# A change to a kernel

A Trainium2 kernel in raw Bass. Each change is traced through the code before it is run; then its result is given, and at the end why.

## The inputs

From the reference program:

~~~python
D_MODEL = 1024
BATCH = 1
SEQ = 256
DEPTH = 2
HEAD_DIM = 64
NORM_EPS = 1e-6
A_HEADS = 8
A_WIDTH = A_HEADS * HEAD_DIM
A_PATTERNS = ((128, 1), (512, 4), (2048, 16))
A_ROT_DIMS = HEAD_DIM // 4
A_ROPE_THETA = 500000.0
B_Q_HEADS = 8
B_KV_HEADS = 2
B_Q_WIDTH = B_Q_HEADS * HEAD_DIM
B_KV_WIDTH = B_KV_HEADS * HEAD_DIM
B_ROPE_THETA = 10000.0
GRID_W = 64
Q_BLOCK = 128
IN_SPLITS = (A_WIDTH, A_WIDTH, A_WIDTH, B_Q_WIDTH, B_KV_WIDTH, B_KV_WIDTH, D_MODEL, D_MODEL)
IN_COLS = sum(IN_SPLITS)
IN_OFFSETS = tuple(int(v) for v in np.cumsum(IN_SPLITS)[:-1])
N_EXPERTS = 32
N_GROUPS = 4
EXPERTS_PER_GROUP = N_EXPERTS // N_GROUPS
TOP_K = 2
D_FF_EXPERT = D_MODEL // 2
MOE_BLOCK = 256
kernel_name = "hybrid_dilated_gqa_grouped_moe_block"
_drawn_inputs = setup_inputs
def setup_inputs(seed: int = 0) -> dict:
    key = jax.random.key(seed)
    ks = jax.random.split(key, 18)
    def nrm(k, shape, scale):
        return jax.random.normal(k, shape, jnp.float32) * scale
    return {
        "x": nrm(ks[0], (BATCH, SEQ, D_MODEL), 1.0),
        "c": nrm(ks[1], (BATCH, D_MODEL), 1.0),
        "w_ada": nrm(ks[2], (DEPTH, D_MODEL, 6 * D_MODEL), 0.5 * D_MODEL ** -0.5),
        "b_ada": nrm(ks[3], (DEPTH, 6 * D_MODEL), 0.02),
        "g_mix": 1.0 + nrm(ks[4], (DEPTH, D_MODEL), 0.02),
        "w_in": nrm(ks[5], (DEPTH, D_MODEL, IN_COLS), D_MODEL ** -0.5),
        "qn_a": 1.0 + nrm(ks[6], (DEPTH, HEAD_DIM), 0.02),
        "kn_a": 1.0 + nrm(ks[7], (DEPTH, HEAD_DIM), 0.02),
        "qn_b": 1.0 + nrm(ks[8], (DEPTH, HEAD_DIM), 0.02),
        "kn_b": 1.0 + nrm(ks[9], (DEPTH, HEAD_DIM), 0.02),
        "w_pa": nrm(ks[10], (DEPTH, A_WIDTH, D_MODEL), A_WIDTH ** -0.5),
        "w_pb": nrm(ks[11], (DEPTH, B_Q_WIDTH, D_MODEL), B_Q_WIDTH ** -0.5),
        "w_out": nrm(ks[12], (DEPTH, D_MODEL, D_MODEL), D_MODEL ** -0.5),
        "g_ffn": 1.0 + nrm(ks[13], (DEPTH, D_MODEL), 0.02),
        "w_router": nrm(ks[14], (D_MODEL, N_EXPERTS), D_MODEL ** -0.5),
        "w_gate": nrm(ks[15], (DEPTH, N_EXPERTS, D_MODEL, D_FF_EXPERT), D_MODEL ** -0.5),
        "w_up": nrm(ks[16], (DEPTH, N_EXPERTS, D_MODEL, D_FF_EXPERT), D_MODEL ** -0.5),
        "w_down": nrm(ks[17], (DEPTH, N_EXPERTS, D_FF_EXPERT, D_MODEL), D_FF_EXPERT ** -0.5),
    }
def setup_inputs(seed=0):
    import zlib
    import numpy as np
    out = dict(_drawn_inputs(seed))
    spreads = {}
    factors = {'g_mix': 5.549, 'qn_a': 8.0, 'kn_a': 5.848, 'qn_b': 8.0, 'kn_b': 5.854}
    for name, (base, spread) in spreads.items():
        noise = np.random.default_rng([zlib.crc32(name.encode()), seed]).standard_normal(out[name].shape)
        drawn = base * np.exp(spread * noise) if base else spread * noise
        out[name] = jnp.asarray(drawn.astype(out[name].dtype))
    for name, factor in factors.items():
        out[name] = (out[name] * factor).astype(out[name].dtype)
    return out
~~~

## The kernel

This version passes the check below. Parts that the changes do not touch are left out, as marked.

~~~python
from contextlib import ExitStack
import numpy as np
import concourse.bass as bass
from concourse import mybir
ALU = mybir.AluOpType
ACT = mybir.ActivationFunctionType
AX = mybir.AxisListType
F32 = mybir.dt.float32
I32 = mybir.dt.int32
P = 128
D = 1024
T = 256
DEPTH = 2
DC = D // P
TT = T // P
E = 64
HA = 8
KVB = 2
NH = 2 * HA
AW = HA * E
IN_COLS = 3 * AW + AW + 2 * KVB * E + 2 * D
NE = 32
NG = 4
EG = NE // NG
FF = D // 2
FC = FF // P
W = 64
NBLK = T // W
SLOTS = 2 * T
SPAD = SLOTS + W
EPS = 1e-6
QSCALE = E ** -0.5
MASKED = -1e37
RSQRT_MAGIC = 1597463007.0
SCRATCH = 512
WARM = (24, 38, 8)
RING = 6
RW = 4096
C_ID, C_ONE, C_UP, C_MASK = 0, 128, 256, 384
C_COSA, C_SINA = 896, 928
C_COSB, C_SINB = 960, 1088
C_IOTA, C_DESC = 1216, 1728
NCONST = 1736
def constants():
    k = np.zeros((P, NCONST), np.float32)
    k[:, C_ID:C_ID + P] = np.eye(P)
    k[:, C_ONE:C_ONE + P] = 1.0
    k[:, C_UP:C_UP + P] = np.triu(np.ones((P, P)), 1)
# ... lines 49 to 52 left out
    def rotary(pos, half, theta):
        freq = np.float32(theta) ** (-np.arange(half, dtype=np.float32) / np.float32(half))
        ang = (pos.astype(np.float32)[:, None] * freq.astype(np.float32)).astype(np.float32).astype(np.float64)
        cos, sin = np.cos(ang), np.sin(ang)
        return np.concatenate([cos, cos], 1), np.concatenate([-sin, sin], 1)
# ... lines 58 to 71 left out
ADA = [(l, jp, cp) for l in range(DEPTH) for jp in range(3) for cp in range(4)]
Z_KINDS = ["qa", "ka", "kb", "qb", "va"]
ZN = [(k, t) for k in Z_KINDS for t in range(TT)]
QN = [(k, t) for k in ("qa", "ka", "kb", "qb") for t in range(TT)]
ADA_BATCHES = len(ADA) // 4
Z_COLS = {"qa": (0, 512), "ka": (512, 512), "va": (1024, 512), "qb": (1536, 512), "kb": (2048, 256)}
GATE_COL = IN_COLS - 2 * D
AFTER_Z = {0: range(4, 8), 1: range(16, 20)}
IN_HEADS = {0: range(8, 16), 1: range(20, 24)}
BATCHES = {0: range(1, 4), 1: range(4, 6)}
def z_filler(l, n):
    return [AFTER_Z[l][n - 1]] if n else []
def filler(l, h):
    return [("gate", h)] + ([("ada", IN_HEADS[l][h // 2])] if h % 2 and h // 2 < len(IN_HEADS[l]) else [])
def weight_items():
    items = [("ada", n) for n in range(4)]
    for l in range(DEPTH):
        for n, k in enumerate(Z_KINDS):
            items += [("z", l, k)] + [("ada", a) for a in z_filler(l, n)]
        for h in range(NH):
            for f in filler(l, h):
                if f[0] == "ada":
                    items.append(f)
                elif f[1] % 4 == 0:
                    items.append(("gate", l, f[1] // 4))
        items += [("pa", l), ("pb", l), ("out", l, 0), ("out", l, 1)]
        for e in range(NE + 1):
            items += [(w, l, e) for w in ("wg", "wu") if e < NE and e != 2]
            items += [("wd", l, e - 1)] if e else []
    return items
def rows_taken(l, h):
    if h < 0:
        return [BATCHES[l][0]]
    return [f[1] // 4 for f in filler(l, h) if f[0] == "ada" and f[1] % 4 == 3]
# ... lines 106 to 136 left out
NBANK = 7
def plan_banks():
    place, before, owner, full = {}, {}, [None] * NBANK, [0] * NBANK
# ... lines 140 to 152 left out
        before[g] = [owner[b]] if owner[b] is not None else []
# ... lines 154 to 157 left out
def build(nc, x, c, w_ada, b_ada, g_mix, w_in, qn_a, kn_a, qn_b, kn_b, w_pa, w_pb, w_out, g_ffn,
          w_router, w_gate, w_up, w_down, const, out, overflow_at=W):
    place, before = plan_banks()
    items = weight_items()
    index = {it: n for n, it in enumerate(items)}
    ctx = ExitStack()
    with ctx:
        def sb(name, shape, dt=F32):
            return ctx.enter_context(nc.sbuf_tensor(name, shape, dt))
        def sem(name):
            return ctx.enter_context(nc.semaphore(name))
        ring = sb("ring", [P, RING, RW])
# ... lines 170 to 178 left out
        cond = sb("cond", [P, DC])
# ... lines 180 to 194 left out
        WORK = 19712
        work = sb("work", [P, WORK])
        at = [0]
        def part(n):
            a = work[:, at[0]:at[0] + n]
            at[0] += n
            assert at[0] <= WORK
            return a
# ... lines 203 to 237 left out
        ones = con[:, C_ONE:C_ONE + P]
# ... lines 239 to 241 left out
        bank = [ctx.enter_context(nc.psum_tensor(f"bank{b}", [P, 512], F32)) for b in range(8)]
        ada_ps = bank[7]
        def ps(g):
            return bank[place[g][0]]
        landed = [sem(f"weights_landed{s}") for s in range(RING)]
        s_third = [sem("third_gate_landed"), sem("third_up_landed")]
        full = [sem(f"bank_full{b}") for b in range(NBANK)]
        s_in = [sem(f"input_landed{n}") for n in range(12)]
        s_xT = sem("xT_chunk_ready")
        s_cexp = sem("cond_tanh")
        s_cond = sem("cond_ready")
        s_ada = sem("ada_item_used")
        s_c32 = sem("cond_copies_ready")
        s_arow = sem("ada_rows_copied")
        s_acol = sem("ada_columns_landed")
        s_kz = sem("key_zeros_ready")
        s_wz = sem("router_zeros_ready")
        s_mod = sem("mod_ready")
        s_sq = sem("squares_ready")
        s_ms = sem("mean_square_taken")
        s_diag = sem("rstd_diag_ready")
        s_hn = sem("h_normed")
        s_h = sem("h_ready")
        s_z = sem("z_copied")
        s_zq = sem("qk_roped")
        s_qT = sem("qkT_ready")
# ... lines 268 to 315 left out
        XC = [s_xsa, s_xsv]
# ... lines 317 to 367 left out
        def bank_wait(pe, g):
            for o in before[g]:
                for s, v in released(o):
                    pe.wait_ge(s, v)
        def full_wait(eng, g):
            b, v = place[g]
            eng.wait_ge(full[b], v)
        def full_inc(ins, g):
            ins.then_inc(full[place[g][0]], 1)
        def used(it):
# ... lines 378 to 382 left out
                return {"wg": s_gd, "wu": s_ud, "wd": s_yd}[k], NE * l + it[2] + 1
            if k == "out" and it[2] == 0:
                return s_out0, l + 1
            g = {"z": lambda: ("Z", l, it[2], TT - 1), "gate": lambda: ("G", l, 2 * it[2] + 1),
                 "pa": lambda: ("PA", l, 3), "pb": lambda: ("PB", l, 3), "out": lambda: ("OUT", l, 3)}[k]()
            b, v = place[g]
            return full[b], v
        def slot_of(it):
            return index[it] % RING
        def weights_wait(eng, it):
            n = index[it]
            eng.wait_ge(landed[n % RING], 16 * (n // RING + 1))
        def rows_8p(w):
            return w.rearrange("(p c) n -> p c n", p=P)
        def rows_128c(w):
            return w.rearrange("(c p) n -> p c n", p=P)
        def expert_src(k, l, e):
            w = {"wg": w_gate, "wu": w_up, "wd": w_down}[k][l]
            w = w[e] if isinstance(e, int) else w[bass.ds(e, 1)].rearrange("a r n -> (a r) n")
            return rows_128c(w) if k == "wd" else rows_8p(w)
        def load(eng, it):
            k = it[0]
            s = slot_of(it)
            buf = ring[:, s, :]
            if k == "ada":
# ... lines 408 to 442 left out
        IN_X, IN_CON, IN_C, IN_B, IN_G, IN_TAB, IN_QK, IN_WR = 0, 1, 2, 3, 4, 6, 7, 11
        block = ctx.enter_context(nc.Block())
        @block.sync
        def _(sp):
            def stream(n):
                if n >= RING:
                    sp.wait_ge(*used(items[n - RING]))
                load(sp, items[n])
# ... lines 451 to 453 left out
            for l in range(DEPTH):
                first = index[("wg", l, 0)]
                while n < first + 6:
                    stream(n)
                    n += 1
                full_wait(sp, ("S", l, NH - 1))
                sp.dma_start(third_gate.rearrange("p (c n) -> p c n", c=DC), expert_src("wg", l, 2)).then_inc(s_third[0], 16)
                if l:
# ... lines 462 to 507 left out
                def tokens(e, j, steady):
                    if steady:
                        pool.wait_ge(s_ud, e + (NE * l - 1))
                    first = pool.value_load(tables[l][0:1, bass.ds(e, 1)] if steady else tables[l][0:1, e:e + 1],
                                            min_val=0, max_val=SLOTS)
                    pool.tensor_copy(xblk[:, j], xs[:, :, bass.ds(first, W)]).then_inc(s_xb, 1)
# ... lines 514 to 527 left out
        def _(act):
# ... lines 529 to 531 left out
            act.wait_ge(s_in[IN_C], 16)
            act.activation(cond[:, :], c_sb[:, :], ACT.Tanh, scale=0.5).then_inc(s_cexp, 1)
            for q in range(4):
                full_wait(act, ("XT", q))
                act.activation(xT[:, 2 * q:2 * q + 2, :], ps(("XT", q))[:, :].rearrange("p (c t) -> p c t", c=2),
                               ACT.Copy).then_inc(s_xT, 1)
            def ada_columns(b):
                l, jp = ADA[4 * b][:2]
                act.wait_ge(s_arow, b + 1)
                for q in range(4):
                    act.dma_start(modraw[64 * (q % 2):64 * (q % 2) + 64, l, 2 * jp + q // 2, :],
                                  adarow[32 * q:32 * q + 1, :].rearrange("a (p c) -> a p c", c=DC)).then_inc(s_acol, 16)
            def squares(l, w):
                for cc in range(DC):
                    if w:
                        act.wait_ge(s_x1, 8 * l + cc + 1)
                    elif l:
                        act.wait_ge(s_x2, 8 * (l - 1) + cc + 1)
                    elif cc == 0:
                        act.wait_ge(s_xT, 4)
                    act.activation(hT[:, cc, :], xT[:, cc, :], ACT.Square).then_inc(s_sq, 1)
            def modulate(l, w):
                act.wait_ge(s_mod, 3 * l + 2 * w + 1)
                for cc in range(DC):
                    act.wait_ge(s_hn, DC * (2 * l + w) + cc + 1)
                    act.activation(hT[:, cc, :], hT[:, cc, :], ACT.Identity, bias=mod[:, l, 3 * w, cc:cc + 1],
                                   scale=mscale[:, l, w, cc:cc + 1]).then_inc(s_h, 1)
            def z_out(l, n):
                k, t = ZN[n]
                g = ("Z", l, k, t)
                full_wait(act, g)
                if k == "va":
                    act.activation(va[:, t, :], ps(g)[:, :], ACT.Copy).then_inc(s_z, 1)
                    return
                q = 8 * l + QN.index((k, t))
                if q >= 2:
                    act.wait_ge(s_zq, q - 1)
                m = 128 if k == "kb" else 512
                if k == "kb":
                    act.activation(vb[:, t, :], ps(g)[:, 128:256], ACT.Copy)
                act.activation(zsq[:, q % 2, 0:m], ps(g)[:, 0:m], ACT.Square)
                act.activation(zraw[:, q % 2, 0:m], ps(g)[:, 0:m], ACT.Copy).then_inc(s_z, 1)
            def qT_out(l, k, t):
                g = ("QT", l, k, t)
                n = 2 if k == "kb" else 4
                full_wait(act, g)
                src = ps(g)[:, 0:n * P].rearrange("p (c t) -> p c t", c=n)
                cols = slice(t * P, (t + 1) * P)
                if k in ("qa", "qb"):
                    act.activation(qT[k][:, :, cols], src, ACT.Copy).then_inc(s_qT, 1)
                else:
                    act.wait_ge(s_kz, l + 1)
                    act.activation(kT[k][0:64, :, 0, cols], src[0:64], ACT.Copy)
                    act.activation(kT[k][64:128, :, 1, cols], src[64:128], ACT.Copy).then_inc(s_qT, 1)
            def exps(l, h):
                b = h % 2
                act.wait_ge(s_nm, NH * l + h + 1)
                if h >= 2:
                    full_wait(act, ("PT", l, h - 2))
                for t in range(TT):
                    src = sm[:, b, t, :] if h < HA else ps(("S", l, h))[:, t * T:(t + 1) * T]
                    ins = act.activation(pr[:, b, t, :], src, ACT.Exp, bias=nmax[:, b, t:t + 1], scale=QSCALE,
                                         accum_out=den[:, b, t:t + 1])
                ins.then_inc(s_exp, 1)
            def pT_out(l, h):
                g = ("PT", l, h)
                full_wait(act, g)
                if h >= 2 and (h - 2) % 4 >= 2:
                    full_wait(act, ("O", l, (h - 2) // 4))
                elif h >= 2:
                    act.wait_ge(s_pv, 4 * l + (h - 2) // 4 + 1)
                act.activation(pT[:, h % 2], ps(g)[:, :].rearrange("p (s t) -> p s t", s=TT), ACT.Copy).then_inc(s_pT, 1)
            def gates(l, p):
                g = ("G", l, p)
                full_wait(act, g)
                act.activation(gth[:, p // 4, 2 * (p % 4):2 * (p % 4) + 2, :],
                               ps(g)[:, :].rearrange("p (c t) -> p c t", c=2), ACT.Tanh, scale=0.5).then_inc(s_g, 1)
            def yT_out(l, q):
                g = ("O", l, q)
                full_wait(act, g)
                act.activation(yT[:, q // 2, 2 * (q % 2):2 * (q % 2) + 2, :],
                               ps(g)[:, :].rearrange("p (c t) -> p c t", c=2), ACT.Copy).then_inc(s_yT, 1)
            for l in range(DEPTH):
                squares(l, 0)
                modulate(l, 0)
                for n, k in enumerate(Z_KINDS):
                    for t in range(TT):
                        z_out(l, n * TT + t)
                    if n:
                        for t in range(TT):
                            qT_out(l, Z_KINDS[n - 1], t)
                for h in range(NH + 1):
                    if h < NH:
                        exps(l, h)
                    if h >= 1:
                        pT_out(l, h - 1)
                    if h < NH:
                        for f in filler(l, h):
                            if f[0] == "gate" and f[1] % 2 == 1:
                                gates(l, f[1] // 2)
                    for b in rows_taken(l, h - 1):
                        ada_columns(b)
                    if h >= 4 and h % 4 == 0:
                        yT_out(l, h // 4 - 1)
                squares(l, 1)
                modulate(l, 1)
                act.wait_ge(s_rmax, l + 1)
                for t in range(TT):
                    ins = act.activation(rt[:, 0, t * NE:(t + 1) * NE], ps(("RT", l))[:, t * P:t * P + NE], ACT.Exp,
                                         bias=rt[:, 1, t:t + 1], scale=1.0, accum_out=rt[:, 2, t:t + 1])
                ins.then_inc(s_rexp, 1)
                for q in range(4):
                    g = ("H2", l, q)
                    full_wait(act, g)
                    act.activation(h2[:, q // 2, 4 * (q % 2):4 * (q % 2) + 4, :],
                                   ps(g)[:, :].rearrange("p (c n) -> p c n", c=4), ACT.Copy).then_inc(s_h2, 1)
                for cc in range(0, DC, 2):
                    g = ("XS", l, cc)
                    full_wait(act, g)
                    act.activation(xs[:, cc, 0:SLOTS], ps(g)[:, :], ACT.Copy).then_inc(s_xsa, 1)
                for q in range(2):
                    g = ("WT", l, q)
                    full_wait(act, g)
                    act.activation(wT[:, 2 * q:2 * q + 2, :], ps(g)[:, :].rearrange("p (s t) -> p s t", s=2),
                                   ACT.Copy).then_inc(s_wT, 1)
                act.wait_ge(s_tab, l + 1)
                def tanh_gate(e, j, s_done, s_tanh):
                    act.wait_ge(s_done, e + 1)
                    act.activation(th[:, j], bank[j][:, 0:256], ACT.Tanh, scale=0.5).then_inc(s_tanh, 1)
                def hidden_T(e, j, s_done, s_ready):
                    act.wait_ge(s_done, e + 1)
                    act.activation(hx[:, j], bank[2 + j][:, 0:256], ACT.Copy).then_inc(s_ready, 1)
                def store(row, e, j, s_done, s_stored, bias=0):
                    first = act.value_load(row, min_val=0, max_val=SLOTS)
                    act.wait_ge(s_done, e + 1)
                    act.wait_ge(s_stored, e + bias)
                    act.activation(ys[:, :, bass.ds(first, W)].rearrange("p (j u) s -> p u j s", j=2),
                                   bank[6 + j][:, :].rearrange("p (u j s) -> p u j s", u=4, j=2),
                                   ACT.Copy).then_inc(s_stored, 1)
                def row(e):
                    return tables[l][0:1, e:e + 1] if isinstance(e, int) else tables[l][0:1, bass.ds(e, 1)]
                def step(e, j):
                    n = e + NE * l
                    if not isinstance(e, int) or e < NE:
                        tanh_gate(n, j, s_ud, s_th)
                    if not isinstance(e, int) or e >= 2:
                        store(row(e - 2), n - 2, j, s_yt, s_ys)
                    if not isinstance(e, int) or e < NE:
                        hidden_T(n, j, s_hd, s_hx)
# ... lines 681 to 699 left out
                for q in range(0, 8, 2):
                    g = ("YS", l, q)
                    full_wait(act, g)
                    act.activation(yd[:, q // 2, 0:512], ps(g)[:, :], ACT.Copy).then_inc(s_yea, 1)
            for q in range(0, 4, 2):
                g = ("FIN", q)
                full_wait(act, g)
                act.activation(fin[:, q // 2, :, 4 * (q % 2):4 * (q % 2) + 4].rearrange("p n c -> p c n"),
                               ps(g)[:, :].rearrange("p (c n) -> p c n", c=4), ACT.Copy).then_inc(s_fin, 1)
            for t in range(TT):
                act.wait_ge(s_fin, t + 1)
# ... lines 711 to 714 left out
        def _(dve):
            steps = [0]
            def link(ins):
                steps[0] += 1
                ins.then_inc(s_link, 1)
                dve.wait_ge(s_link, steps[0])
            def inv_sqrt(n):
                v, y, nh, t = nw[:, 0, 0:n], rstd[:, 0:n], nw[:, 1, 0:n], nw[:, 2, 0:n]
                link(dve.tensor_scalar(t.bitcast(I32), v.bitcast(I32), 1, None, ALU.logical_shift_right))
                link(dve.tensor_scalar(y.bitcast(I32), t.bitcast(I32), -1.0, RSQRT_MAGIC, ALU.mult, ALU.add))
                dve.tensor_scalar(nh, v, -0.5, None, ALU.mult)
                for _ in range(3):
                    link(dve.tensor_tensor(t, y, y, ALU.mult))
                    link(dve.tensor_tensor(t, t, nh, ALU.mult))
                    link(dve.scalar_tensor_tensor(y, t, 1.5, y, ALU.add, ALU.mult))
            dve.wait_ge(s_in[IN_C], 16)
            dve.wait_ge(s_cexp, 1)
            link(dve.scalar_tensor_tensor(cond[:, :], cond[:, :], 1.0, c_sb[:, :], ALU.add, ALU.mult))
            dve.tensor_scalar(cond[:, :], cond[:, :], 0.5, None, ALU.mult).then_inc(s_cond, 1)
            dve.wait_ge(s_cond, 1)
            dve.tensor_copy(cond32[:, :, :], cond[:, :].unsqueeze(2).to_broadcast([P, DC, 32])).then_inc(s_c32, 1)
            def take_rows(b):
                dve.wait_ge(s_ada, 4 * (b + 1))
                if b >= 2:
                    dve.wait_ge(s_acol, 64 * (b - 1))
                if b == 1:
                    full_wait(dve, ("AC",))
                dve.tensor_copy(adarow[:, :], ada_ps[:, :]).then_inc(s_arow, 1)
            def take_mod(b):
                l, jp = ADA[4 * b][:2]
                dve.wait_ge(s_in[IN_B], 16)
                if b == 0:
                    full_wait(dve, ("AC",))
                    raw = ps(("AC",))[:, 0:2 * DC].rearrange("p (c j) -> p j c", j=2)
                else:
                    dve.wait_ge(s_acol, 64 * b)
                    raw = modraw[:, l, 2 * jp:2 * jp + 2, :]
                ins = dve.tensor_tensor(mod[:, l, 2 * jp:2 * jp + 2, :], raw, b_sb[:, l, 2 * jp:2 * jp + 2, :], ALU.add)
                link(ins)
                if jp == 1:
                    ins = dve.tensor_scalar(ghalf[:, l], mod[:, l, 2], 0.5, None, ALU.mult)
                else:
                    w = jp // 2
                    dve.wait_ge(s_in[IN_G + w], 16)
                    ins = dve.scalar_tensor_tensor(mscale[:, l, w], mod[:, l, 3 * w + 1], 1.0, g_sb[:, w, l],
                                                   ALU.add, ALU.mult)
                ins.then_inc(s_mod, 1)
            def norm(l, w):
                g = ("MS", l, w)
                full_wait(dve, g)
                dve.tensor_scalar(nw[:, 0, 0:TT], ps(g)[:, 0:TT * P:P], 1.0 / D, EPS, ALU.mult, ALU.add).then_inc(s_ms, 1)
                dve.wait_ge(s_ms, 2 * l + w + 1)
                inv_sqrt(TT)
                dve.wait_ge(s_in[IN_CON], 16)
                for t in range(TT):
                    ins = dve.tensor_scalar(diag[:, t, :], ident, rstd[:, t:t + 1], None, ALU.mult)
                ins.then_inc(s_diag, 1)
                g = ("RB", l, w)
                full_wait(dve, g)
                for cc in range(DC):
                    dve.tensor_tensor(hT[:, cc, :], xT[:, cc, :], ps(g)[:, 0:T], ALU.mult).then_inc(s_hn, 1)
                if w == 0 and l == 0:
                    take_rows(0)
                    take_mod(0)
            def qk(l, k, t):
                q = 8 * l + QN.index((k, t))
                b = q % 2
                heads = 2 if k == "kb" else HA
                m = heads * E
                dve.wait_ge(s_z, 10 * l + ZN.index((k, t)) + 1)
                raw = zraw[:, b, 0:m].rearrange("p (h e) -> p h e", e=E)
                o = zq[:, b, 0:m].rearrange("p (h e) -> p h e", e=E)
                t1 = ztmp[:, 0, 0:m].rearrange("p (h e) -> p h e", e=E)
                t2 = ztmp[:, 1, 0:m].rearrange("p (h e) -> p h e", e=E)
                link(dve.tensor_reduce(nw[:, 3, 0:heads], zsq[:, b, 0:m].rearrange("p (h e) -> p h e", e=E), AX.X, ALU.add))
                link(dve.tensor_scalar(nw[:, 0, 0:heads], nw[:, 3, 0:heads], 1.0 / E, EPS, ALU.mult, ALU.add))
                inv_sqrt(heads)
                if q % 8 >= 2:
                    full_wait(dve, ("QT", l) + QN[q % 8 - 2])
                rope_all = k in ("qb", "kb")
                link(dve.tensor_tensor(raw, raw, rstd[:, 0:heads].unsqueeze(2).to_broadcast([P, heads, E]), ALU.mult))
                dve.wait_ge(s_in[IN_TAB], 16)
                dve.wait_ge(s_in[IN_QK + {"qa": 0, "ka": 1, "qb": 2, "kb": 3}[k]], 16)
                gain = qk_gain[:, {"qa": 0, "ka": 1, "qb": 2, "kb": 3}[k], l, :].unsqueeze(1).to_broadcast([P, heads, E])
                if not rope_all:
                    link(dve.tensor_tensor(o, raw, gain, ALU.mult))
                    cos = con[:, C_COSA + t * 16:C_COSA + (t + 1) * 16].unsqueeze(1).to_broadcast([P, heads, 16])
                    sl = con[:, C_SINA + t * 16:C_SINA + t * 16 + 8].unsqueeze(1).to_broadcast([P, heads, 8])
                    sh = con[:, C_SINA + t * 16 + 8:C_SINA + t * 16 + 16].unsqueeze(1).to_broadcast([P, heads, 8])
                    dve.tensor_tensor(t1[:, :, 0:16], o[:, :, 0:16], cos, ALU.mult)
                    dve.tensor_tensor(t2[:, :, 0:8], o[:, :, 8:16], sl, ALU.mult)
                    link(dve.tensor_tensor(t2[:, :, 8:16], o[:, :, 0:8], sh, ALU.mult))
                    dve.tensor_tensor(o[:, :, 0:16], t1[:, :, 0:16], t2[:, :, 0:16], ALU.add).then_inc(s_zq, 1)
                else:
                    link(dve.tensor_tensor(raw, raw, gain, ALU.mult))
                    cos = con[:, C_COSB + t * E:C_COSB + (t + 1) * E].unsqueeze(1).to_broadcast([P, heads, E])
                    dve.tensor_tensor(t1, raw, cos, ALU.mult)
                    for a in range(2):
                        c0 = C_SINB + t * E + a * 32
                        for half in range(2):
                            s = con[:, c0 + half * 16:c0 + half * 16 + 16].unsqueeze(1).to_broadcast([P, heads, 16])
                            lo, hi = a * 32 + half * 16, a * 32 + (1 - half) * 16
                            ins = dve.tensor_tensor(t2[:, :, lo:lo + 16], raw[:, :, hi:hi + 16], s, ALU.mult)
                    link(ins)
                    if k == "qb":
                        dve.tensor_tensor(o, t1, t2, ALU.add).then_inc(s_zq, 1)
                    else:
                        o2 = zq[:, b, 0:2 * m].rearrange("p (h d e) -> p h d e", d=2, e=E)
                        dve.tensor_tensor(o2[:, :, 0, :], t1, t2, ALU.add)
                        dve.tensor_tensor(o2[:, :, 1, :], t1, t2, ALU.add).then_inc(s_zq, 1)
            def head_max(l, h):
                n = NH * l + h
                b = h % 2
                g = ("S", l, h)
                full_wait(dve, g)
                if h >= 2:
                    dve.wait_ge(s_exp, n - 1)
                if h < HA:
                    for t in range(TT):
                        ins = dve.tensor_tensor_reduce(
                            out=sm[:, b, t, :], in0=ps(g)[:, t * T:(t + 1) * T],
                            in1=con[:, C_MASK + t * T:C_MASK + (t + 1) * T], scale=1.0, scalar=-3e38,
                            op0=ALU.add, op1=ALU.max, accum_out=mx[:, b, t:t + 1])
                    link(ins)
                else:
                    link(dve.tensor_reduce(mx[:, b, :], ps(g)[:, :].rearrange("p (t s) -> p t s", t=TT), AX.X, ALU.max))
                dve.tensor_scalar(nmax[:, b, :], mx[:, b, :], -QSCALE, None, ALU.mult).then_inc(s_nm, 1)
            def normalise(l, h):
                b = h % 2
                dve.wait_ge(s_exp, NH * l + h + 1)
                link(dve.reciprocal(rden[:, b, :], den[:, b, :]))
                for t in range(TT):
                    ins = dve.tensor_scalar(pr[:, b, t, :], pr[:, b, t, :], rden[:, b, t:t + 1], None, ALU.mult)
                ins.then_inc(s_pn, 1)
            def merge(l):
                for q in range(4):
                    g = ("PA", l, q)
                    full_wait(dve, g)
                    if q == 0:
                        dve.wait_ge(s_g, 8 * (l + 1))
                    a = gth[:, 0, 2 * q:2 * q + 2, :]
                    dve.scalar_tensor_tensor(a, a, 1.0, ps(g)[:, :].rearrange("p (c t) -> p c t", c=2),
                                             ALU.add, ALU.mult).then_inc(s_ma, 1)
                for q in range(4):
                    g = ("PB", l, q)
                    full_wait(dve, g)
                    a, b = gth[:, 0, 2 * q:2 * q + 2, :], gth[:, 1, 2 * q:2 * q + 2, :]
                    dve.scalar_tensor_tensor(b, b, 1.0, ps(g)[:, :].rearrange("p (c t) -> p c t", c=2),
                                             ALU.add, ALU.mult).then_inc(s_mb, 1)
                    dve.wait_ge(s_mb, 4 * l + q + 1)
                    dve.wait_ge(s_ma, 4 * l + q + 1)
                    dve.tensor_tensor(a, a, b, ALU.add).then_inc(s_m, 1)
            def residual(l, name, gate, s):
                for cc in range(DC):
                    g = (name, l, cc // 2)
                    full_wait(dve, g)
                    dve.scalar_tensor_tensor(xT[:, cc, :], ps(g)[:, (cc % 2) * T:(cc % 2 + 1) * T], gate[:, cc:cc + 1],
                                             xT[:, cc, :], ALU.mult, ALU.add).then_inc(s, 1)
            def route(l):
# ... lines 874 to 888 left out
                def first_max(src, best, onehot):
                    link(dve.tensor_reduce(col(best), tg(src), AX.X, ALU.max))
                    link(dve.tensor_tensor(tg(4), tg(src), bc(best), ALU.is_equal))
                    link(dve.tensor_tensor(tg(4), tg(4), d, ALU.mult))
                    link(dve.tensor_reduce(col(5), tg(4), AX.X, ALU.max))
                    link(dve.tensor_tensor(tg(onehot), tg(4), bc(5), ALU.is_equal))
# ... lines 895 to 904 left out
                link(dve.tensor_tensor(tg(10), tg(10), bc(14), ALU.mult))
                dve.tensor_tensor(rt[:, 15, :], rt[:, 8, :], rt[:, 10, :], ALU.add).then_inc(s_sel, 1)
                link(dve.reciprocal(col(16), col(11)))
                link(dve.tensor_tensor(col(16), col(16), col(14), ALU.mult))
# ... lines 909 to 922 left out
                for t in range(TT):
                    link(dve.tensor_scalar(sel_t[:, t], iota, rt[:, 5, t:t + 1], None, ALU.is_equal))
                    dve.scalar_tensor_tensor(sel_s[:, t], iota, rt[:, 6, t:t + 1], sel_t[:, t],
                                             ALU.is_equal, ALU.add).then_inc(s_S, 1)
                full_wait(dve, ("START", l))
                st = ps(("START", l))
# ... lines 929 to 935 left out
                for t in range(TT):
                    link(dve.tensor_scalar(sel_w[:, t], iota, rt[:, 6, t:t + 1], rt[:, 20, t:t + 1], ALU.is_equal, ALU.mult))
                    dve.scalar_tensor_tensor(sel_w[:, t], sel_t[:, t], rt[:, 19, t:t + 1], sel_w[:, t],
                                             ALU.mult, ALU.add).then_inc(s_Wm, 1)
            def swish(e, j, s_tanh, s_swish, s_hid):
                dve.wait_ge(s_tanh, e + 1)
                dve.scalar_tensor_tensor(sw[:, j], th[:, j], 1.0, bank[j][:, 0:256], ALU.add, ALU.mult).then_inc(s_swish, 1)
                dve.wait_ge(s_swish, e + 1)
                dve.scalar_tensor_tensor(hs[:, j], sw[:, j], 0.5, bank[j][:, 256:512], ALU.mult, ALU.mult).then_inc(s_hid, 1)
            def result(e, j, s_done, s_copied):
                dve.wait_ge(s_done, e + 1)
                dve.tensor_copy(yb[:, j], bank[4 + j][:, :]).then_inc(s_copied, 1)
            for l in range(DEPTH):
                norm(l, 0)
                for k, t in QN:
                    qk(l, k, t)
                for h in range(-1, NH):
                    if h >= 0:
                        head_max(l, h)
                        normalise(l, h)
                    for b in rows_taken(l, h):
                        take_rows(b)
                merge(l)
                for b in BATCHES[l][:2]:
                    take_mod(b)
                dve.wait_ge(s_mod, 3 * l + 2)
                residual(l, "OUT", ghalf[:, l], s_x1)
                norm(l, 1)
                route(l)
                for b in BATCHES[l][2:]:
                    take_mod(b)
                for cc in range(1, DC, 2):
                    g = ("XS", l, cc)
                    full_wait(dve, g)
                    dve.tensor_copy(xs[:, cc, 0:SLOTS], ps(g)[:, :]).then_inc(s_xsv, 1)
# ... lines 971 to 998 left out
        def _(pe):
            order = iter(psum_groups())
            def begin(g):
                assert next(order) == g, g
                bank_wait(pe, g)
            pe.wait_ge(s_in[IN_X], 16)
            pe.wait_ge(s_in[IN_CON], 16)
            for q in range(4):
# ... lines 1007 to 1011 left out
                full_inc(ins, g)
            def keep_clock(l, n):
                for _ in range(n):
                    pe.transpose(bank[NBANK - 1][:, 0:P], ident, ident)
            def norm(l, w):
                g = ("MS", l, w)
                begin(g)
                for cc in range(DC):
                    pe.wait_ge(s_sq, 8 * (2 * l + w) + cc + 1)
                    for t in range(TT):
                        ins = pe.matmul(ps(g)[:, t * P:(t + 1) * P], hT[:, cc, t * P:(t + 1) * P], ones,
                                        start=(cc == 0 and t == 0), stop=(cc == DC - 1), skip_group_check=True)
                full_inc(ins, g)
                keep_clock(l, WARM[0])
                g = ("RB", l, w)
                begin(g)
                pe.wait_ge(s_diag, 2 * l + w + 1)
                for t in range(TT):
                    ins = pe.matmul(ps(g)[:, t * P:(t + 1) * P], ones, diag[:, t, :], start=True, stop=True)
                full_inc(ins, g)
            def ada(n):
                l, jp, cp = ADA[n]
                if n % 4 == 0 and n:
                    pe.wait_ge(s_arow, n // 4)
                if n == 0:
                    pe.wait_ge(s_c32, 1)
                weights_wait(pe, ("ada", n))
                wt = ring[:, slot_of(("ada", n)), :].rearrange("p (c n) -> p c n", c=2)
                for k in range(2):
                    for q in range(4):
                        ins = pe.matmul(ada_ps[32 * q:32 * q + 32, :], cond32[:, 2 * cp + k, :],
                                        wt[:, k, q * 512:(q + 1) * 512], start=(cp == 0 and k == 0),
                                        stop=(cp == 3 and k == 1), skip_group_check=True)
                ins.then_inc(s_ada, 1)
            def z(l, k):
                it = ("z", l, k)
                n = Z_COLS[k][1]
                wt = ring[:, slot_of(it), 0:DC * n].rearrange("p (c n) -> p c n", c=DC)
                for t in range(TT):
                    g = ("Z", l, k, t)
                    begin(g)
                    if t == 0:
                        weights_wait(pe, it)
                    for cc in range(DC):
                        if t == 0 and k == Z_KINDS[0]:
# ... lines 1057 to 1060 left out
            def qk_T(l, k, t):
                q = 8 * l + QN.index((k, t))
                g = ("QT", l, k, t)
                begin(g)
                pe.wait_ge(s_zq, q + 1)
                for n in range(2 if k == "kb" else 4):
                    ins = pe.transpose(ps(g)[:, n * P:(n + 1) * P], zq[:, q % 2, n * P:(n + 1) * P], ident)
                full_inc(ins, g)
            def scores(l, h):
                g = ("S", l, h)
                begin(g)
                if h < HA:
                    pe.wait_ge(s_qT, 8 * l + 4)
                    q, k = qT["qa"][:, h // 2], kT["ka"][:, h // 2, h % 2]
                else:
                    pe.wait_ge(s_qT, 8 * l + 8)
                    q, k = qT["qb"][:, (h - HA) // 2], kT["kb"][:, (h - HA) // 4, h % 2]
                for t in range(TT):
                    ins = pe.matmul(ps(g)[:, t * T:(t + 1) * T], q[:, t * P:(t + 1) * P], k, start=True, stop=True)
                full_inc(ins, g)
            def probs_T(l, h):
                g = ("PT", l, h)
                begin(g)
                pe.wait_ge(s_pn, NH * l + h + 1)
                for s in range(TT):
                    for t in range(TT):
                        ins = pe.transpose(ps(g)[:, (s * TT + t) * P:(s * TT + t + 1) * P],
                                           pr[:, h % 2, t, s * P:(s + 1) * P], ident)
                full_inc(ins, g)
            def values(l, pair):
# ... lines 1091 to 1093 left out
                if pair == 0:
                    pe.wait_ge(s_z, 10 * l + ZN.index(("va", TT - 1)) + 1)
                if pair == HA // 2:
                    pe.wait_ge(s_z, 10 * l + ZN.index(("kb", TT - 1)) + 1)
                pe.wait_ge(s_pT, NH * l + 2 * pair + 2)
                for s in range(TT):
                    for u in range(2):
# ... lines 1101 to 1108 left out
            def gate(l, m):
# ... lines 1110 to 1114 left out
                if m % 4 == 0:
                    weights_wait(pe, it)
                for cc in range(DC):
                    ins = pe.matmul(ps(g)[:, (m % 2) * T:(m % 2 + 1) * T], wt[:, cc, (m % 4) * P:(m % 4 + 1) * P],
# ... lines 1119 to 1121 left out
            def project(l, name, it, br):
                wt = ring[:, slot_of(it), :].rearrange("p (c n) -> p c n", c=4)
                for q in range(4):
                    g = (name, l, q)
                    begin(g)
                    if q == 0:
                        weights_wait(pe, it)
                        pe.wait_ge(s_yT, 4 * l + 2 * br + 2)
                    for u in range(2):
# ... lines 1131 to 1135 left out
            def project_out(l):
                for half in range(2):
                    it = ("out", l, half)
                    weights_wait(pe, it)
                    wt = ring[:, slot_of(it), :].rearrange("p (c n) -> p c n", c=4)
                    for q in range(4):
# ... lines 1142 to 1156 left out
            def route(l):
# ... lines 1158 to 1164 left out
                            pe.wait_ge(s_h, 16 * l + DC + cc + 1)
                        ins = pe.matmul(ps(g)[:, t * P:(t + 1) * P], hT[:, cc, t * P:(t + 1) * P], wr_sb[:, cc:cc + 4, :],
                                        start=(cc == 0), stop=(cc == DC - 1))
                full_inc(ins, g)
                for q in range(4):
                    g = ("H2", l, q)
                    begin(g)
                    for n in range(4):
                        t, cc = q // 2, 4 * (q % 2) + n
                        ins = pe.transpose(ps(g)[:, n * P:(n + 1) * P], hT[:, cc, t * P:(t + 1) * P], ident)
                    full_inc(ins, g)
                sel = rt[:, 15, :]
                keep_clock(l, WARM[1])
                g = ("CNT", l)
                begin(g)
                pe.wait_ge(s_sel, l + 1)
                for t in range(TT):
                    ins = pe.matmul(ps(g)[0:NE, 0:P], sel[:, t * NE:(t + 1) * NE], ones, start=(t == 0), stop=(t == TT - 1))
                full_inc(ins, g)
                g = ("POS", l)
                begin(g)
                pe.matmul(ps(g)[:, 0:NE], upper, sel[:, 0:NE], start=True, stop=False, skip_group_check=True)
                pe.matmul(ps(g)[:, NE:2 * NE], ones, sel[:, 0:NE], start=False, stop=False, skip_group_check=True)
                pe.matmul(ps(g)[:, NE:2 * NE], upper, sel[:, NE:2 * NE], start=False, stop=False, skip_group_check=True)
                pe.wait_ge(s_cnt, l + 1)
                ins = pe.matmul(ps(g)[:, 0:2 * NE], ccol[:, :], upper[0:NE, 0:NE].unsqueeze(1).to_broadcast([NE, 2, NE]),
                                start=False, stop=True, skip_group_check=True)
                full_inc(ins, g)
                g = ("START", l)
                begin(g)
                for t in range(TT):
                    pe.matmul(ps(g)[:, NE:2 * NE], ones, sel[:, t * NE:(t + 1) * NE], start=(t == 0), stop=(t == TT - 1))
                ins = pe.matmul(ps(g)[:, 0:NE], ccol[:, :], upper[0:NE, 0:NE], start=True, stop=True)
                full_inc(ins, g)
                keep_clock(l, WARM[2])
                for cc in range(DC):
                    g = ("XS", l, cc)
                    begin(g)
                    if cc == 0:
                        pe.wait_ge(s_h2, 4 * l + 4)
                    for t in range(TT):
                        if cc == 0:
                            pe.wait_ge(s_S, TT * l + t + 1)
                        ins = pe.matmul(ps(g)[:, :], h2[:, t, cc, :], sel_s[:, t], start=(t == 0), stop=(t == TT - 1))
                    full_inc(ins, g)
                for q in range(2):
                    g = ("WT", l, q)
# ... lines 1212 to 1217 left out
                    full_inc(ins, g)
            def gate_up(g, wt, dst, xb, s):
                wv = wt.rearrange("p (c n) -> p c n", c=DC)
                for cc in range(DC):
                    for half in range(2):
                        ins = pe.matmul(dst[64 * half:64 * half + 64, g * 256:g * 256 + 256], xb[:, cc, :],
                                        wv[:, cc, half * 256:half * 256 + 256],
                                        start=(cc == 0 and g == 0), stop=(cc == DC - 1), skip_group_check=True)
                if s is not None:
                    ins.then_inc(s, 1)
            def hidden_T(j, s):
                for v in range(2):
                    ins = pe.transpose(bank[2 + j][:, v * P:(v + 1) * P], hs[:, j, v * P:(v + 1) * P], ident)
                ins.then_inc(s, 1)
            def down(wt, j, s):
                wv = wt.rearrange("p (c n) -> p c n", c=FC)
                for half in range(2):
                    for v in range(2):
                        for out_half in range(2):
                            m = 2 * half + v
                            ins = pe.matmul(bank[4 + j][64 * out_half:64 * out_half + 64, :],
                                            hx[:, j, v * P + 64 * half:v * P + 64 * half + 64],
                                            wv[:, m, out_half * 512:out_half * 512 + 512],
                                            start=(m == 0), stop=(m == FC - 1), skip_group_check=True)
                ins.then_inc(s, 1)
            def result_T(j, s):
                for u in range(4):
                    ins = pe.transpose(bank[6 + j][:, u * P:(u + 1) * P], yb[:, j, u * P:(u + 1) * P], ident)
                ins.then_inc(s, 1)
# ... lines 1247 to 1250 left out
                def weights(k, e, i, j):
                    if known and e == 2 and k != "wd":
                        pe.wait_ge(s_third[k == "wu"], 16 * (l + 1))
                        return third_up[:, :] if k == "wu" else third_gate
                    it = index[(k, l, e if known else 4 + j - (k == "wd"))]
                    pe.wait_ge(landed[it % RING], (0 if known else (i - 2) * 16) + 16 * (it // RING + 1))
                    return ring[:, it % RING, :]
# ... lines 1258 to 1376 left out
_INS = ["x", "c", "w_ada", "b_ada", "g_mix", "w_in", "qn_a", "kn_a", "qn_b", "kn_b", "w_pa", "w_pb", "w_out",
        "g_ffn", "w_router", "w_gate", "w_up", "w_down"]
def kernel(**inputs):
# ... lines 1380 to 1385 left out
    for name, a in given:
        arrays[f"in_{name}_dram"] = a
        args.append(nc.dram_tensor(f"in_{name}_dram", a.shape, mybir.dt.from_np(a.dtype), kind="ExternalInput").ap())
    args.append(nc.dram_tensor("out_0_dram", (1, T, D), F32, kind="ExternalOutput").ap())
# ... lines 1390 to 1393 left out
~~~

## The check

Each version is built for the chip and then run in the instruction-level simulator with its race detector on. The run must end, and the outputs must be finite and agree with the reference within bounds. A version can fail by a data race, a semaphore race, a deadlock, NaN or inf, wrong values, a read of memory that it has not written, or a refusal by the build. The simulator fills memory that was never written with NaN and refuses most reads of bytes that still belong to an earlier tile. The race detector takes semaphore waits and drains, with what follows from them, as order. Queue order serves between TensorE's matmuls and transposes, except in the row-tile case below; on another engine it does not order a compute instruction's write after an earlier compute instruction's read, whatever the distance. It also counts as data races, when nothing orders them, two engines on one PSUM bank and 32-partition quadrant, reads included; two matmuls from different row tiles of one tiling mode into one bank and quadrant; and two Pool instructions in which different Q7 cores both read or both write the same 16 partitions, the cores being counted from each operand's start partition. A wait on an engine's compute instruction covers its earlier compute instructions. Most reads of SBUF or PSUM bytes last written under another tensor's name are refused, padding included.

## Change 1, to the kernel above

~~~diff
--- before.py
+++ after.py
@@ -33,7 +33,7 @@
 MASKED = -1e37
 RSQRT_MAGIC = 1597463007.0
 SCRATCH = 512
-WARM = (24, 38, 8)
+WARM = (30, 12, 42, 14)
 RING = 6
 RW = 4096
 C_ID, C_ONE, C_UP, C_MASK = 0, 128, 256, 384
@@ -83,6 +83,8 @@
     return [AFTER_Z[l][n - 1]] if n else []
 def filler(l, h):
     return [("gate", h)] + ([("ada", IN_HEADS[l][h // 2])] if h % 2 and h // 2 < len(IN_HEADS[l]) else [])
+def next_item(l, h):
+    return [f[1] for f in filler(l, h + 2) if f[0] == "ada"] if h + 2 < NH else []
 def weight_items():
     items = [("ada", n) for n in range(4)]
     for l in range(DEPTH):
@@ -252,6 +254,8 @@
         s_cond = sem("cond_ready")
         s_ada = sem("ada_item_used")
         s_c32 = sem("cond_copies_ready")
+        s_asc = sem("ada_item_scaled")
+        s_asum = sem("ada_item_summed")
         s_arow = sem("ada_rows_copied")
         s_acol = sem("ada_columns_landed")
         s_kz = sem("key_zeros_ready")
@@ -392,6 +396,8 @@
         def weights_wait(eng, it):
             n = index[it]
             eng.wait_ge(landed[n % RING], 16 * (n // RING + 1))
+        def ada_rows(n):
+            return ring[:, slot_of(("ada", n)), :].rearrange("p (c n) -> p c n", c=2)
         def rows_8p(w):
             return w.rearrange("(p c) n -> p c n", p=P)
         def rows_128c(w):
@@ -541,6 +547,12 @@
                 for q in range(4):
                     act.dma_start(modraw[64 * (q % 2):64 * (q % 2) + 64, l, 2 * jp + q // 2, :],
                                   adarow[32 * q:32 * q + 1, :].rearrange("a (p c) -> a p c", c=DC)).then_inc(s_acol, 16)
+            def ada_scale(n):
+                cp = ADA[n][2]
+                weights_wait(act, ("ada", n))
+                act.wait_ge(s_cond, 1)
+                wt = ada_rows(n)
+                act.activation(wt[:, 0, :], wt[:, 0, :], ACT.Copy, scale=cond[:, 2 * cp:2 * cp + 1]).then_inc(s_asc, 1)
             def squares(l, w):
                 for cc in range(DC):
                     if w:
@@ -617,6 +629,9 @@
                 for n, k in enumerate(Z_KINDS):
                     for t in range(TT):
                         z_out(l, n * TT + t)
+                        if t == 0:
+                            for a in z_filler(l, n):
+                                ada_scale(a)
                     if n:
                         for t in range(TT):
                             qT_out(l, Z_KINDS[n - 1], t)
@@ -629,6 +644,8 @@
                         for f in filler(l, h):
                             if f[0] == "gate" and f[1] % 2 == 1:
                                 gates(l, f[1] // 2)
+                    for a in next_item(l, h):
+                        ada_scale(a)
                     for b in rows_taken(l, h - 1):
                         ada_columns(b)
                     if h >= 4 and h % 4 == 0:
@@ -740,6 +757,13 @@
                 if b == 1:
                     full_wait(dve, ("AC",))
                 dve.tensor_copy(adarow[:, :], ada_ps[:, :]).then_inc(s_arow, 1)
+            def ada_sum(n):
+                cp = ADA[n][2]
+                weights_wait(dve, ("ada", n))
+                dve.wait_ge(s_asc, n - 3)
+                wt = ada_rows(n)
+                dve.scalar_tensor_tensor(wt[:, 0, :], wt[:, 1, :], cond[:, 2 * cp + 1:2 * cp + 2], wt[:, 0, :],
+                                         ALU.mult, ALU.add).then_inc(s_asum, 1)
             def take_mod(b):
                 l, jp = ADA[4 * b][:2]
                 dve.wait_ge(s_in[IN_B], 16)
@@ -948,11 +972,18 @@
             for l in range(DEPTH):
                 norm(l, 0)
                 for k, t in QN:
+                    if t == 0:
+                        for a in z_filler(l, Z_KINDS.index(k)):
+                            ada_sum(a)
                     qk(l, k, t)
+                for a in z_filler(l, len(Z_KINDS) - 1):
+                    ada_sum(a)
                 for h in range(-1, NH):
                     if h >= 0:
                         head_max(l, h)
                         normalise(l, h)
+                        for a in next_item(l, h):
+                            ada_sum(a)
                     for b in rows_taken(l, h):
                         take_rows(b)
                 merge(l)
@@ -1029,6 +1060,7 @@
                 for t in range(TT):
                     ins = pe.matmul(ps(g)[:, t * P:(t + 1) * P], ones, diag[:, t, :], start=True, stop=True)
                 full_inc(ins, g)
+                keep_clock(l, WARM[1])
             def ada(n):
                 l, jp, cp = ADA[n]
                 if n % 4 == 0 and n:
@@ -1036,7 +1068,14 @@
                 if n == 0:
                     pe.wait_ge(s_c32, 1)
                 weights_wait(pe, ("ada", n))
-                wt = ring[:, slot_of(("ada", n)), :].rearrange("p (c n) -> p c n", c=2)
+                wt = ada_rows(n)
+                if n >= 4:
+                    pe.wait_ge(s_asum, n - 3)
+                    for q in range(4):
+                        ins = pe.matmul(ada_ps[32 * q:32 * q + 32, :], ones[:, 0:32], wt[:, 0, q * 512:(q + 1) * 512],
+                                        start=(cp == 0), stop=(cp == 3), skip_group_check=True)
+                    ins.then_inc(s_ada, 1)
+                    return
                 for k in range(2):
                     for q in range(4):
                         ins = pe.matmul(ada_ps[32 * q:32 * q + 32, :], cond32[:, 2 * cp + k, :],
@@ -1174,7 +1213,7 @@
                         ins = pe.transpose(ps(g)[:, n * P:(n + 1) * P], hT[:, cc, t * P:(t + 1) * P], ident)
                     full_inc(ins, g)
                 sel = rt[:, 15, :]
-                keep_clock(l, WARM[1])
+                keep_clock(l, WARM[2])
                 g = ("CNT", l)
                 begin(g)
                 pe.wait_ge(s_sel, l + 1)
@@ -1196,7 +1235,7 @@
                     pe.matmul(ps(g)[:, NE:2 * NE], ones, sel[:, t * NE:(t + 1) * NE], start=(t == 0), stop=(t == TT - 1))
                 ins = pe.matmul(ps(g)[:, 0:NE], ccol[:, :], upper[0:NE, 0:NE], start=True, stop=True)
                 full_inc(ins, g)
-                keep_clock(l, WARM[2])
+                keep_clock(l, WARM[3])
                 for cc in range(DC):
                     g = ("XS", l, cc)
                     begin(g)
~~~

### Trace

1. The diff, hunk by hunk.
 - `WARM` grows from three entries to four: 30, 12, 42, 14.
 - `next_item(l, h)` returns the ada items of `filler(l, h + 2)` when `h + 2 < NH`.
 - Two semaphores are added: `s_asc` and `s_asum`.
 - `ada_rows(n)` is a view `[P, 2, 2048]` of the ring slot of item `("ada", n)`.
 - ScalarE gains `ada_scale(n)`: row block 0 of the slot times a cond column, in place, `s_asc` +1.
 - ScalarE calls it after the `t == 0` `z_out`, and in the head loop for `next_item(l, h)`.
 - VectorE gains `ada_sum(n)`: block 1 times cond plus block 0 into block 0, `s_asum` +1. It is called around `qk` and in the head loop.
 - TensorE gains `keep_clock(l, WARM[1])` after RB, writing `bank[6][:, 0:128]`.
 - TensorE's `ada(n)` for `n >= 4` waits `s_asum` and issues four matmuls with `ones[:, 0:32]` instead of eight with `cond32`.
 - The two later `keep_clock` calls take `WARM[2]` and `WARM[3]`.

2. WARM indices. Uses after the change are 0 (after MS), 1 (after RB), 2 (before CNT) and 3 (after START). Four entries cover these, so the indices are in range.

3. The new `keep_clock` after RB. It writes bank 6 with no wait. Does bank 6 hold a live group there? Before MS finishes, TensorE has waited on `s_sq` for all eight chunks. For `w = 1` those follow `s_x1`, so the OUT groups have been read by then. RB itself is the live candidate, since VectorE reads `ps(g)[:, 0:T]` after `full_inc`. Its bank comes from `plan_banks`, whose deciding lines are partly left out. This stays open and carries no weight.

4. Algebra of the new ada matmul. The old form is the sum over k of cond column `2*cp+k` times `wt[:, k]`. The new form has `wt0 * cond[2cp] + wt1 * cond[2cp+1]`, then a ones matmul over the 128 partitions. Every output row of the 32 gets the same sum. `start=(cp == 0)` is one instruction per quadrant of bank 7, and later cp values accumulate. The PSUM page of the Trainium skill makes zero regions per bank and quadrant, so four quadrants started separately do not disturb each other. The values agree.

5. Operand legality. ScalarE takes a `[P, 1]` fp32 scale. VectorE has two SBUF tensor inputs and a pointer scalar, all starting at partition 0, so the Trainium skill's quadrant hold in its VectorE page does not arise. The in-place output names exactly in1's elements. `cond` is final at `s_cond` 1; ScalarE waits for that, and VectorE waited for it before `cond32`. `ones` lies in `con`, and TensorE waited on `s_in[IN_CON]` at its start. These close.

6. Slot lifetime. Who may refill the slot while it is being scaled? The printed stream line is `sp.wait_ge(*used(items[n - RING]))`; the ada case of `used` is left out. TensorE raises `s_ada` after the matmuls, which wait on `s_asum`, and that follows `s_asc`. A refill keyed to that increment would be ordered. The landed waits are `16 * (n // RING + 1)` on all three engines, consistent with one another.

7. Counting `s_asc` and `s_asum` in the z phase, l = 0. `z_filler(0, n)` gives [] for n = 0, then 4, 5, 6, 7 for n = 1..4. ScalarE calls `ada_scale(4..7)` in that order and `s_asc` becomes 1, 2, 3, 4. VectorE calls `ada_sum(4)` before `qk(ka, 0)`, 5 before kb, 6 before qb, and 7 after the loop. Its waits `n - 3` are 1, 2, 3, 4. TensorE's `s_asum` waits for 4..7 are also 1..4. The first four match.

8. Head phase, l = 0: which items does `next_item` reach? `filler(l, h)` carries an ada item for odd h, namely `IN_HEADS[l][h // 2]`, with `IN_HEADS[0] = range(8, 16)`.
 - h = 1 carries 8, h = 3 carries 9, and so on to h = 15 carrying 15.
 - `next_item(0, h)` looks at `h + 2`: h = 0 gives `filler(0, 2)`, with no ada item; h = 1 gives `filler(0, 3)`, so [9]; h = 3 gives [10]; h = 13 gives [15]; h = 14 and above give [].
 - Item 8 would need h = -1.

9. Is `next_item(0, -1)` ever evaluated? ScalarE's loop is `for h in range(NH + 1):`, which starts at 0. VectorE's loop is `for h in range(-1, NH):`, but its call stands under `if h >= 0:` beside `head_max` and `normalise`. So neither engine evaluates it. Could the z phase supply item 8? `AFTER_Z[0]` is `range(4, 8)`, ending at 7. `ada_scale` and `ada_sum` are new names, and all their calls appear in the diff. Item 8 is therefore neither scaled nor summed. The same holds at l = 1 for item 20, first of `range(20, 24)`.

10. Consequence on VectorE. At h = 1, after `head_max(0, 1)` and `normalise(0, 1)`, it calls `ada_sum(9)`, which executes `dve.wait_ge(s_asc, n - 3)`, that is `s_asc >= 6`. ScalarE has made 4 increments in the z phase. At its h = 1 it runs `exps(0, 1)`, `pT_out(0, 0)`, `gates(0, 0)` and then `ada_scale(9)`, giving at most 5. The next increment is `ada_scale(10)` at h = 3.

11. Can ScalarE reach h = 3? At h = 2 it runs `exps(0, 2)`, which waits `s_nm >= 3`. The third `s_nm` increment comes from `head_max(0, 2)` on VectorE, issued after the stuck `ada_sum(9)`. VectorE waits for ScalarE's sixth increment, while ScalarE waits for VectorE's third maximum. Neither can move.

12. Could the wait be met some other way? `s_asc` has only the one incrementing line, in `ada_scale`. TensorE independently stalls in `ada(8)`: `pe.wait_ge(s_asum, n - 3)` needs 5, while `s_asum` stands at 4 after item 7. The fifth increment could come only from `ada_sum(9)`, itself blocked. The exact place of `ada(8)` in TensorE's head loop is left out, but the cycle in steps 10 and 11 does not depend on it. If `ada_scale(9)` waits for its weights for ever, the value stays at 4 and VectorE is stuck all the same.

13. Does an earlier failure precede this? The z phase counts match (step 7), operands are legal (step 5), and the in-place ring accesses are ordered by `landed`, `s_asc` and `s_asum`. `take_rows(1)` runs at h = -1 after `ada(4..7)`, with `s_ada >= 8`: four increments from items 0..3 and four from 4..7, which the new branch still gives. Only the bank of RB (step 3) is unsettled, and no printed line shows a conflict there.

14. Weighing. The certain fault is the missing item 8: the lookahead of two heads starts at h = 0, so the first head item is never prepared, while the thresholds `n - 3` count it. It holds on every schedule and stops the kernel in layer 0 near head 1. A race through bank 6 after RB is only possible and rests on unseen lines. The forecast is that the run hangs, with VectorE waiting on `s_asc` for 6 and ScalarE waiting on `s_nm`.

Verdict before the run: it deadlocks (chance of passing: 3 in 100).

### Result

The version deadlocked.

~~~text
DeadlockException: Deadlock detected!
simulate(): machine quiescent with 23 timeline(s) still parked — deadlock:
  Core 0: DVE waits for ACT, ACT waits for DVE.
  The program has branches, so an instruction said to be still to come may never run.
  Core 0: DVE is stuck at I-2491 (TensorScalarPtr, kernel.py:765): ada_item_scaled (Sem132) is 5 and must be >= 6. ACT I-933 (Activation, kernel.py:555) would add 1, but comes 11 instructions after I-917, where ACT is stuck; 12 more instructions would add to it.
  Core 0: ACT is stuck at I-917 (EventSemaphore, just before kernel.py:605): neg_max_ready (Sem148) is 2 and must be >= 3. DVE I-2497 (TensorScalarPtr, kernel.py:865) would add 1, but comes 6 instructions after I-2491, where DVE is stuck; 29 more instructions would add to it.
  Core 0: PL is stuck at I-388 (Memset, kernel.py:507): x_after_mixer (Sem159) is 0 and must be
~~~

## Trying a fix

Steps 8 to 11 found it. `ada_item_scaled` stands at 5, from items 4 to 7 and 9, while `ada_sum(9)` needs 6; ScalarE waits for `neg_max_ready` 3 in `exps(0, 2)`. Items 8 and 20 need both calls from `next_item(l, -1)` before head 0. The PL line is cut.

~~~diff
--- before.py
+++ after.py
@@ -636,4 +636,6 @@
                         for t in range(TT):
                             qT_out(l, Z_KINDS[n - 1], t)
+                for a in next_item(l, -1):
+                    ada_scale(a)
                 for h in range(NH + 1):
                     if h < NH:
@@ -983,6 +985,6 @@
                         head_max(l, h)
                         normalise(l, h)
-                        for a in next_item(l, h):
-                            ada_sum(a)
+                    for a in next_item(l, h):
+                        ada_sum(a)
                     for b in rows_taken(l, h):
                         take_rows(b)
~~~

`next_item(l, -1)` gives 8 in layer 0 and 20 in layer 1, so both engines prepare 4 to 23 in order and every `n - 3` matches. Item 8 refills the slot of item 5, likely used in the z phase, so the earlier waits should close no new cycle. The main remaining risk is the unwaited `keep_clock` after RB, which writes bank 6, since the bank plan is left out. A pass is likelier than not. Chance of passing: 83 in 100.

The patched version passed the check.

The run confirms that items 8 and 20 were the gap. It does not settle the chip, where the patched version was not run, nor does it test either hunk alone. The patch cures the fault and keeps the whole change. It adds some order: in layer 0 `take_rows(1)` and `head_max(0, 0)` now come after `ada_sum(8)`, and `exps(0, 0)` after `ada_scale(8)`, so all three also wait for item 8's weights. Layer 1 has the same order with `take_rows(4)` and item 20. That item 5 was used in the z phase was a guess at left-out lines.

## Why change 1 failed

A threshold that is an item's index less a constant holds only if every item from the first counted one passes the incrementing call, in order. Here the branch `if n >= 4:` fixes the first item, and `n - 3` counts from it. Before the change, `ada(n)` took each item's weights straight from the ring with `cond32`, so no other engine had to prepare an item. These are plain semaphore waits in the code, so a chip would hang as well (not run).

The trace in hindsight. The forecast was right. Steps 8 and 9 decided it, and steps 10 and 11 give the cycle.

Step 12 left open whether the value would be 4 or 5; the message says 5, so the weights of item 9 had landed. Step 6 rested on the left-out ada case of `used`. Step 3 left the bank of RB open because `plan_banks` is partly left out. The patched version keeps `keep_clock(l, WARM[1])` and passed, so the check found no fault there; that settles nothing about the chip.

To carry over. When a lookahead helper shifts work to an earlier loop trip and waits count items by index, list the items actually produced, starting with the first, and check on each engine that the trip which must produce it runs.
